# A change to a kernel

A Trainium2 kernel in raw Bass. Each change is traced through the code before it is run; then its result is given, and at the end why.

## The inputs

From the reference program:

~~~python
D_MODEL = 1024
BATCH = 1
SEQ = 256
DEPTH = 4
N_MIXERS = 3
HEAD_DIM = 64
RMS_EPS = 1e-6
NSA_HEADS = 16
NSA_GROUPS = 4
NSA_REP = NSA_HEADS // NSA_GROUPS
NSA_KV = NSA_GROUPS * HEAD_DIM
CMP_BLOCK = 32
CMP_STRIDE = 16
CMP_HIDDEN = 256
SLC_BLOCK = 64
SLC_TOPK = 16
WINDOW = 512
WIN_QBLOCK = 128
NSA_Q_CHUNK = 64
NSA_IN = NSA_HEADS * HEAD_DIM + 6 * NSA_KV + 3 * NSA_HEADS
NSA_SPLITS = [NSA_HEADS * HEAD_DIM + i * NSA_KV for i in range(7)]
MOBA_HEADS = 16
MOBA_BLOCK = 256
MOBA_TOPK = 3
MOBA_Q_CHUNK = 32
CONV_WIDTH = 3
D_FF = -(-8 * D_MODEL // (3 * 256)) * 256
DEPTH_2 = 2
MEM_LEN = 256
N_MIXERS_2 = 2
N_LAYERS_A = (DEPTH_2 + 1) // 2
N_LAYERS_B = DEPTH_2 // 2
MEM_HEADS = 4
MEM_HEAD_DIM = 128
MEM_W = MEM_HEADS * MEM_HEAD_DIM
CHUNK = 128
A_WIDTH = D_MODEL
A_GROUPS = 8
A_GROUP_DIM = A_WIDTH // A_GROUPS
MLA_HEADS = 8
Q_LORA = 512
KV_LORA = 256
NOPE_DIM = 128
ROPE_DIM = 64
V_DIM = 128
QK_DIM = NOPE_DIM + ROPE_DIM
ROPE_BASE = 10000.0
Q_BLOCK = 128
def setup_inputs(seed=0):
    out = dict(first_inputs(seed))
    for name, value in second_inputs(seed + 1).items():
        if name != "x":
            out[name + "_2"] = value
    return out
def setup_inputs(seed=0):
    import zlib
    import numpy as np
    out = dict(_drawn_inputs(seed))
    spreads = {}
    factors = {'mem_norm_g_2': 3.344,
     'mem_qn_g_2': 4.887,
     'mem_kn_g_2': 3.466,
     'a_ln_b_2': 2.711,
     'b_q_norm_g_2': 3.79,
     'b_qn_g_2': 3.256,
     'b_kn_g_2': 5.362,
     'moe_b_group_2': 3.065,
     'moe_b_expert_2': 3.12}
    for name, (base, spread) in spreads.items():
        noise = np.random.default_rng([zlib.crc32(name.encode()), seed]).standard_normal(out[name].shape)
        drawn = base * np.exp(spread * noise) if base else spread * noise
        out[name] = __import__('jax').numpy.asarray(drawn.astype(out[name].dtype))
    for name, factor in factors.items():
        out[name] = (out[name] * factor).astype(out[name].dtype)
    return out
~~~

## The kernel

This version passes the check below. Parts that the changes do not touch are left out, as marked.

~~~python
import concourse.bass as bass
from concourse import mybir
from contextlib import ExitStack
import numpy as np
def const_table():
    p = np.arange(128)
    parts, at, n = {}, {}, 0
    def add(name, a):
        nonlocal n
        parts[name] = np.broadcast_to(np.asarray(a, np.float32), (128, np.asarray(a).shape[-1]))
        at[name] = n
        n += parts[name].shape[1]
# ... lines 13 to 32 left out
NSLOT = 21
NSCR = 13824
def blocks_kernel(nc, a, out, upto=None, marks=None):
# ... lines 36 to 38 left out
    def sb(name, shape, dt=F32):
# ... lines 40 to 46 left out
    def call(f, *args, **kw):
        return lambda: f(*args, **kw)
# ... lines 49 to 66 left out
        def wait(self, *tokens):
            for t in tokens:
                if t is not None and self.met.get(t[0].name, 0) < t[1]:
                    self.met[t[0].name] = t[1]
                    self.ops.append(call(self.e.wait_ge, t[0], t[1]))
# ... lines 72 to 75 left out
        def do(self, op, *tokens):
            self.wait(*tokens)
            op = self.tagged(op)
            self.count += 1
            self.ops.append(lambda: op().then_inc(self.sem, 1))
            return (self.sem, self.count)
# ... lines 82 to 90 left out
    with ctx:
        RINGR, RING = both("RING", [128, NSLOT, 1024])
        (XH0, FH0), (XL0, FL0), (XH1, FH1), (XL1, FL1) = (both(n, [128, k, 256]) for n, k in (
            ("XH0", 8), ("XL0", 8), ("XH1", 12), ("XL1", 12)))
        XH, XL = [XH0, XH1], [XL0, XL1]
        H = sb("H", [128, 8, 256])
        G, FG = both("G", [128, 12, 256])
# ... lines 98 to 101 left out
        RC = sb("RC", [128, 2, 2])
        SQ = sb("SQ", [128, 2, 256])
# ... lines 104 to 108 left out
        SCR = sb("SCR", [128, NSCR])
        PS = ctx.enter_context(nc.psum_tensor("PS", [128, 8, 512], F32))
        pe, act, dve, pool, sp = (Queue(*n) for n in (
            ("s_pe", nc.tensor), ("s_act", nc.scalar), ("s_dve", nc.vector), ("s_pool", nc.gpsimd), ("s_sp", nc.sync)))
# ... lines 113 to 126 left out
        def section(name, j, first=0, end=None):
# ... lines 128 to 130 left out
        def raws(name, j, end=None):
# ... lines 132 to 180 left out
        free, lent, once = [(i, []) for i in range(NSLOT)], [], {}
# ... lines 182 to 198 left out
        def lend(name, tokens):
            lent.extend((i, list(tokens)) for i in group_of[name])
            pump()
        def lend_once(name, tokens):
            once[name] = None
            lent.insert(0, (group_of[name][0], list(tokens)))
            pump()
# ... lines 206 to 234 left out
        def prep_low():
            b, t = halves.pop(0)
            _, c, wh, wl = w_at[b]
# ... lines 238 to 259 left out
        def release(x, token):
            assert token[0] is pe.sem
            h, c, _, _ = w_at[x // 1024]
# ... lines 263 to 317 left out
        def vtile(xi, ks, cols, per_block, banks, x_tokens, halfway=None):
            for n, k in enumerate(ks):
# ... lines 320 to 325 left out
                end = (n + 1) % per_block == 0 or n == len(ks) - 1
# ... lines 327 to 381 left out
        x_free = {0: [], 1: []}
# ... lines 383 to 387 left out
        def split_into(xi, k, src, tokens, gain=None):
            xh, xl = XH[xi][:, k, :], XL[xi][:, k, :]
            if gain is None:
                t1 = act.do(call(act.e.activation, xh, src, ACT.Copy), *tokens, *x_free[xi])
                fill_in()
                t2 = dve.do(call(dve.e.tensor_tensor, xl, src, f32(xh), ALU.subtract), t1)
            else:
                t1 = act.do(call(act.e.activation, xh, src, ACT.Copy, scale=gain), *tokens, *x_free[xi])
# ... lines 396 to 416 left out
        def rstd_bcast(bank, mean=1024):
# ... lines 418 to 422 left out
            t1 = dve.do(call(dve.e.tensor_scalar, x, o, 1.0 / mean, 1e-6, op0=ALU.mult, op1=ALU.add), t, dve.last)
# ... lines 424 to 427 left out
        def rstd_cols(bank, dst, mean=1024):
# ... lines 429 to 435 left out
            t1 = dve.do(call(dve.e.tensor_scalar, x, PS[:, bank, 0:2], 1.0 / mean, 1e-6, op0=ALU.mult, op1=ALU.add),
# ... lines 437 to 451 left out
        def add_residual(k, o, t, bank_release=None):
            t1 = dve.do(call(dve.e.tensor_tensor, H[:, k, :], o, H[:, k, :], ALU.add), t, h_tok[k])
            h_tok[k] = t1
            return t1
        def new_h(k, gain, split=True):
# ... lines 457 to 459 left out
        def out_begin(ks, banks):
            outs = [PS[:, b, 256 * h:256 * h + 256] for b in banks for h in range(2)]
            tokens, steps = grid(1, ks, outs, x_tok[1], (True, False, True, False))
            def go():
                for b in banks:
                    pe.wait(*bank_free[b])
                for _ in steps:
                    first["n"] += 1
                    yield
            first = dict(ks=ks, outs=outs, tokens=tokens, steps=go(), banks=banks, n=0)
            return first
        def out_proj(first, banks, evict):
# ... lines 472 to 484 left out
            for m in range(8):
# ... lines 486 to 496 left out
                t1 = add_residual(m, o, t)
# ... lines 498 to 503 left out
        def ffn(i, next_gain, hook=None):
# ... lines 505 to 519 left out
            def chain(f, b, tu):
                p = f % 2
                t1, sg, t2 = temp(p, 0), temp(p, 1), temp(p, 2)
                ta = dve.do(call(dve.e.tensor_tensor, t1, PS[:, b, 0:256], rb, ALU.mult), tu, t_rb)
                ts = act.do(call(act.e.activation, sg, t1, ACT.Silu), ta)
                tb = dve.do(call(dve.e.tensor_tensor, t2, PS[:, b, 256:512], rb, ALU.mult))
# ... lines 526 to 572 left out
            for d in range(8):
                bank = 4 + d // 2
                o = PS[:, bank, 256 * (d % 2):256 * (d % 2) + 256]
                t1 = add_residual(d, o, down_tok[d | 1])
# ... lines 577 to 582 left out
        def attention(n, unit, P_at, PT_at, width, finish, causal=True, sb=(2, 3), tb=(4, 5), ob=(6, 7), fill=None,
                      free=None):
            mark("attn_" + Queue.phase[0])
            heads = len(unit(0)["heads"])
            NP = 3
# ... lines 588 to 591 left out
            fill = fill or (lambda s, i: None)
            places = lambda at, n: at if isinstance(at, list) else [SCR[:, at + width * i:at + width * i + width] for i in range(n)]
            P, PT = places(P_at, NP * heads), places(PT_at, 2 * heads)
# ... lines 595 to 597 left out
            free = lasts() if free is None else free
            p_free, t_free = [free] * NP, [free] * 2
            def A(u):
                w = unit(u)
                for h, hd in enumerate(w["heads"]):
# ... lines 603 to 605 left out
                    for i, (x, nn, l, r, s0, s1) in enumerate(ms):
                        f = call(pe.e.matmul,
                            PS[:, b, x:x + nn], l, r, start=s0, stop=s1, skip_group_check=True)
                        pe.wait(*hd.get("wait", ()))
# ... lines 610 to 733 left out
        def nsa(j):
# ... lines 735 to 752 left out
            GB = SCR[:, gate_at + 96:gate_at + 192].rearrange("p (t c) -> p t c", t=2)
# ... lines 754 to 764 left out
            tz = None
            for ap in (SCR[64:128, ks_at:ks_at + 2048].rearrange("p (g t) -> p g t", g=8)[:, 0::2, :],
# ... lines 767 to 769 left out
                tz = pool.do(call(pool.e.memset, ap, 0.0), pool.last, *prior)
# ... lines 771 to 797 left out
            for i in range(4):
# ... lines 799 to 807 left out
                if i == 1:
                    t_rc = cols_of_rb(7, rb, t_rb)
# ... lines 810 to 831 left out
            pe.wait(*blk_tok.values(), *bank_free[6])
# ... lines 833 to 928 left out
            for br, (cols, per) in enumerate(((304, 3), (256, 4))):
# ... lines 930 to 939 left out
                if br == 0:
                    t1 = act.do(call(act.e.activation, GB[:, :, :], GB[:, :, :], ACT.Exp, scale=-1.0), tg)
                    t1 = dve.do(call(dve.e.tensor_scalar, GB[:, :, :], GB[:, :, :], 1.0, None, op0=ALU.add), t1)
# ... lines 943 to 945 left out
            def fill(s, i):
# ... lines 947 to 988 left out
        def moba():
# ... lines 990 to 993 left out
            for ap in (KZ[64:128, 0::2, :], KZ[0:64, 1::2, :]):
                tz = pool.do(call(pool.e.memset, ap, 0.0), pool.last, *prior)
# ... lines 996 to 1005 left out
            t_rc = cols_of_rb(6, rb, t_rb)
# ... lines 1007 to 1026 left out
            for n in range(2):
                for tt in range(2):
                    b = 2 * n + tt
                    v_tok = act.do(call(act.e.activation, V[:, tt, 512 * n:512 * n + 512], PS[:, b, :], ACT.Copy,
                                        scale=RC[:, 0, tt:tt + 1]), vts[n], t_rc, *prior)
# ... lines 1032 to 1036 left out
            def fill(s, i):
                if s < 7 and i < 2 and s + 1 + i < 8:
                    proj(s + 1 + i, 1 - i)
                if s == 7 and i == 2:
                    out.append(out_begin(range(8), (0, 1)))
                if s >= 8:
                    for _ in range(((2, 1, 1), (1, 1, 0), (1, 0, 0))[s - 8][i]):
                        next(out[0]["steps"])
# ... lines 1045 to 1050 left out
            attention(8, unit, 8192, 8192 + 2304, 384, o_split(), fill=fill)
            return out[0], (4, 5, 6, 7)
        def conv():
# ... lines 1054 to 1056 left out
            Z = [SCR[:, 256 + 258 * i:256 + 258 * (i + 1)] for i in range(2)]
            Y = [SCR[:, 1024 + 256 * i:1280 + 256 * i] for i in range(2)]
            CC = [SCR[:, 1536 + 256 * i:1792 + 256 * i] for i in range(2)]
            for i in range(2):
                tz = pool.do(call(pool.e.memset, Z[i][:, 0:2], 0.0), pool.last, *prior)
            for d in range(8):
# ... lines 1063 to 1075 left out
                if d == 7:
                    out = [out_begin(range(8), (6, 7))]
                    for _ in range(6):
                        next(out[0]["steps"])
# ... lines 1080 to 1084 left out
                t = dve.do(call(dve.e.tensor_tensor, z[:, 2:258], u_, cc, ALU.mult), ts[1], t, tz)
# ... lines 1086 to 1136 left out
        def mem_kv():
            prior = lasts()
            kv, steps = vtiles(1, range(8), (0, 2))
            next(steps)
            rb, t_rb = rstd_bcast(7)
            refill()
            next(steps)
# ... lines 1144 to 1148 left out
            for _ in steps:
# ... lines 1150 to 1156 left out
            KM = SCR[:, 2048:3072].rearrange("p (t c) -> p t c", t=2)
            JK = SCR[:, 3072:3200]
            ss, m2, y, t0, t1 = small(0, 2, 4), small(8, 2), small(10, 2, 4), small(18, 8), small(26, 8)
            for tt in range(2):
                for h in range(4):
                    t = squares(ss[:, tt, h:h + 1], PS[:, tt, 128 * h:128 * h + 128], JK, kv[0], act.last, *prior)
# ... lines 1163 to 1167 left out
            t = inv_sqrt(small(10, 8), small(34, 8), t, (t0, t1))
# ... lines 1169 to 1176 left out
        def to_features(src, heads, dst, banks, tokens, gain=None, free=(), engines=(dve, act)):
            out_t = []
            for h in range(heads):
                b = banks[(h // 2) % len(banks)]
                if h % 2 == 0:
                    pe.wait(*bank_free[b])
                for tt in range(2):
                    t = pe.do(call(pe.e.transpose, PS[:, b, 256 * (h % 2) + 128 * tt:256 * (h % 2) + 128 * tt + 128],
                                   src[:, tt, 128 * h:128 * h + 128], ident), *tokens)
                if h % 2:
                    d = dst[:, h - 1:h + 1, :].rearrange("p h t -> p (h t)")
                    if engines[h // 2 % 2] is act:
                        t = act.do(call(act.e.activation, d, PS[:, b, :], ACT.Copy, scale=1.0 if gain is None else gain),
                                   t, *free)
                    else:
                        t = dve.do(call(dve.e.tensor_scalar, d, PS[:, b, :], 1.0 if gain is None else gain, None,
                                        op0=ALU.mult), t, *free)
                    bank_free[b] = [t]
                    out_t.append(t)
            return out_t
        def query_scales(ss, dst, n, c, mean, tokens, at):
            c2 = small(at, 2)
            x = small(at + 2, 2, n)
            xf, y0, tmp = small(at + 2, 2 * n), small(at + 2 + 2 * n, 2 * n), small(at + 2 + 4 * n, 2 * n)
            wide = lambda ap: ap.unsqueeze(2).broadcast_to([128, 2, n])
            t = dve.do(call(dve.e.tensor_tensor, c2, c, c, ALU.mult), *tokens)
            t = chain(dve, t, call(dve.e.tensor_tensor, x, ss, wide(c2), ALU.mult),
                      call(dve.e.tensor_scalar, xf, xf, 1.0 / mean, 1e-6, op0=ALU.mult, op1=ALU.add))
            t = inv_sqrt(xf, xf, t, (y0, tmp))
            t = dve.do(call(dve.e.tensor_scalar, xf, xf, -float(mean) ** -0.5, None, op0=ALU.mult), t)
            return dve.do(call(dve.e.tensor_tensor, dst, x, wide(c), ALU.mult), t)
        def mem_queries(i, banks, vt, QM, QT, tbanks, free):
            g = small(318, 1)
            tg = dve.do(call(dve.e.tensor_tensor, g, prm("mem_qn", i), prm("mem_kn", i), ALU.mult), *free)
            ta = act.do(call(act.e.activation, QM[:, 0, :], PS[:, banks[0], :], ACT.Copy), vt, *free)
            td = dve.do(call(dve.e.tensor_copy, QM[:, 1, :], PS[:, banks[1], :]), vt)
            bank_free[banks[0]], bank_free[banks[1]] = [ta], [td]
            def turned():
                return to_features(QM, 4, QT, tbanks, [ta, td, tg], gain=g)
            return [ta, td], turned
        def mem_scales(QM, JK, tokens, r, t_r, at):
            ss, ns = small(at, 2, 4), small(at + 8, 2, 4)
            for tt in range(2):
                for h in range(4):
                    ts = squares(ss[:, tt, h:h + 1], QM[:, tt, 128 * h:128 * h + 128], JK[:, 0:128], act.last, *tokens)
            return ns, query_scales(ss, ns, 4, r, 128, [ts, t_r], at + 18)
        def mem_attention(QT, tq, ns, tn, P_at, PT_at, fill, **more_):
            def unit(u):
                return dict(heads=[dict(
                    score=[(0, 256, QT[:, u, 0:128], MEMK[:, u, :], True, True),
                           (256, 256, QT[:, u, 128:256], MEMK[:, u, :], True, True)],
                    wait=(*tq, *mem["k"]), scale=(ns[:, 0, u:u + 1], ns[:, 1, u:u + 1]), gate=None,
                    v=[MEMV[:, kb, 128 * u:128 * u + 128] for kb in range(2)])], o=u, first=True, last=True, extra=None)
            pe.wait(mem["v"])
            dve.wait(tn)
            attention(4, unit, P_at, PT_at, 512, o_split(8), causal=False, fill=fill, **more_)
        MEM_FIRST = (8, 9, 10, 11, 0, 1, 2, 3, 4, 5, 6, 7)
        def gmlp(KM, t_km):
# ... lines 1235 to 1239 left out
            QM = SCR[:, 8192:9216].rearrange("p (t c) -> p t c", t=2)
            QT = SCR[:, 9216:10240].rearrange("p (h t) -> p h t", h=4)
            JK = SCR[:, 10240:10752]
            prior = lasts()
            lend_once("av0", prior)
            vs, steps = vtiles(0, range(8), (4, 6))
            next(steps)
            refill()
            rb, t_rb = rstd_bcast(2)
            next(steps)
            refill()
            next(steps)
            mem["k"] = to_features(KM, 4, MEMK, (0, 1), [t_km], free=prior)
            refill()
            next(steps)
            t_rc = cols_of_rb(3, rb, t_rb)
            refill()
            for n in range(2):
                for tt in range(2):
                    b = 4 + 2 * n + tt
                    tv = act.do(call(act.e.activation, VV[:, tt, 512 * n:512 * n + 512], PS[:, b, :], ACT.Gelu,
                                     scale=RC[:, 0, tt:tt + 1]), vs[n], t_rc, *prior)
# ... lines 1262 to 1285 left out
            tq, turned = mem_queries(0, (0, 1), vt, QM, QT, (0, 1), prior)
            tu = [None] * 8
            def u_tile(k):
# ... lines 1289 to 1294 left out
                if k == 7:
                    done_with(0, t)
                    lend("x0", [t])
                    lend("g", [tu[k]])
                    lend("norm", [tu[k]])
# ... lines 1300 to 1302 left out
            tqt = turned()
            ns, tn = mem_scales(QM, JK, [*tq, *prior], RC[:, 0, :], t_rc, 0)
            u_tile(1)
            def fill(s, i):
                if i == 0 and s < 6:
                    u_tile(2 + s)
                if (s, i) == (2, 2):
                    lend("xe", [t_vn[1]])
                    lend_once("oe", [t_vn[1]])
            st["ahead"] = 5
            P = [flat(x[:, 2 * i:2 * i + 2, :]) for i in range(3) for x in (FH1, FL1)]
            mem_attention(QT, tqt, ns, tn, P[0:3], P[3:5], fill, sb=(0, 1), tb=(4, 5), ob=(6, 7), free=x_free[1])
            x_free[1] = [pe.last, act.last, dve.last]
            for k in range(8):
                tu[k] = act.do(call(act.e.activation, U[:, k, :], U[:, k, :], ACT.Gelu), tu[k])
            first = out_begin(MEM_FIRST, (2, 3))
            pe.wait(mem["ws"])
            dve.wait(mem["bs"])
            def mix(gi):
# ... lines 1322 to 1329 left out
                t = dve.do(call(dve.e.tensor_tensor, tmp3, PS[:, b, 0:256].rearrange("p (n t) -> p n t", n=2), bs,
                                ALU.add), t, *([x_tok[1][gi - 4]] if gi >= 4 else [*tqt, tn]))
# ... lines 1332 to 1336 left out
            for k in range(8):
                next(first["steps"])
# ... lines 1339 to 1342 left out
                if k == 5:
                    lend_once("av1", [pe.last])
            return first, (4, 5, 6, 7)
        def mla(rest_of_moe):
            st["ahead"] = 8
            x_free[1] = reclaim("x1")
# ... lines 1349 to 1351 left out
            S = lambda at, n: SCR[:, at:at + n]
            QNT = S(0, 2048).rearrange("p (h t) -> p h t", h=8)
            QRT = S(2048, 1024).rearrange("p (h t) -> p h t", h=4)
            KNT = S(3072, 2048).rearrange("p (h t) -> p h t", h=8)
            KZR = S(5120, 2048).rearrange("p (h t) -> p h t", h=8)
            VT = S(7168, 2048).rearrange("p (t c) -> p t c", t=2)
            QM = S(0, 1024).rearrange("p (t c) -> p t c", t=2)
            QT = S(1024, 1024).rearrange("p (h t) -> p h t", h=4)
            CQ = S(5632, 1024).rearrange("p (t c) -> p t c", t=2)
            CKV = S(6656, 512).rearrange("p (t c) -> p t c", t=2)
            QI = S(7168, 1024).rearrange("p (t h c) -> p t h c", t=2, h=8)
            QIf = S(7168, 1024).rearrange("p (t c) -> p t c", t=2)
            QR = S(8192, 1024).rearrange("p (t h c) -> p t h c", t=2, h=8)
            QRf = S(8192, 1024).rearrange("p (t c) -> p t c", t=2)
            QN = S(9216, 2048).rearrange("p (t c) -> p t c", t=2)
            KR = S(11264, 128).rearrange("p (t c) -> p t c", t=2)
            KRR = S(11392, 128).rearrange("p (t c) -> p t c", t=2)
            X0H, X0L = (x[:, :, :].rearrange("p k t -> p (k t)") for x in (FH0, FL0))
            KT = X0H.rearrange("p (t c) -> p t c", t=2)
            KRH = X0L[:, 0:1024].rearrange("p (t h c) -> p t h c", t=2, h=8)
            KRf = X0L[:, 0:1024].rearrange("p (t c) -> p t c", t=2)
            TAB = [FG[:, i, :].rearrange("p (w t c) -> p w t c", w=4, t=2) for i in range(2)]
            JK = FG[:, 3:5, :].rearrange("p k t -> p (k t)")
            prior = lasts()
            TT = lambda o, x, y, op: call(dve.e.tensor_tensor, o, x, y, op)
            flat2 = lambda ap: ap.rearrange("p k t -> p (k t)")
            gp = small(46, 1)
            t_gp = dve.do(TT(gp, prm("qn_nope"), prm("kn_nope"), ALU.mult), *prior)
# ... lines 1380 to 1386 left out
            next(steps)
# ... lines 1388 to 1394 left out
            t_tab = rope_tables(TAB, FG[:, 2, :], FG[:, 5, :], prior)
            next(steps)
            refill(3)
            r = RC[:, 0, :]
            t_rc = rstd_cols(6, r)
# ... lines 1400 to 1408 left out
            for tt in range(2):
                t1 = squares(ss1[:, tt, 1:2], CKV[:, tt, :], JK[:, 0:256], t_kr, act.last, *prior)
                t1 = squares(ss1[:, tt, 2:3], KR[:, tt, :], JK[:, 0:64], act.last)
            next(steps)
            latent(4, [t_kr], 6)
            t_ckv_read = latent(5, [t_kr], 7)
            refill(3)
            next(steps)
            done_with(0, zs[1])
            x0_free = list(x_free[0])
            tok = {}
            def up(name, ks, banks, dst, free, n=2):
                pe.wait(*bank_free[banks[0]], *bank_free[banks[1]])
                t = vtile(1, ks, 512, 2, banks, x_tok[1])
                fill_in()
                a_ = act.do(call(act.e.activation, dst[:, 0, :], PS[:, banks[0], :], ACT.Copy), t, *free)
                d_ = dve.do(call(dve.e.tensor_copy, dst[:, 1, :], PS[:, banks[1], :]), t, *free)
                bank_free[banks[0]], bank_free[banks[1]] = [a_], [d_]
                tok[name] = [a_, d_]
                tok[name, "pe"] = t
                refill(n)
            tcq = [dve.do(call(dve.e.tensor_copy, CQ[:, 0, :], PS[:, 0, :]), zs[0], *prior),
                   act.do(call(act.e.activation, CQ[:, 1, :], PS[:, 1, :], ACT.Copy), zs[0], *prior)]
            bank_free[0], bank_free[1] = tcq[0:1], tcq[1:2]
            tq, turned = mem_queries(1, (3, 4), zs[1], QM, QT, (3, 4), prior)
            up("k0", (4, 5), (2, 5), KT[:, :, 0:512], x0_free, 0)
            latent(0, tcq, 0)
            latent(1, tcq, 1)
            refill(1)
            up("k1", (4, 5), (6, 7), KT[:, :, 512:1024], x0_free, 0)
            latent(2, tcq, 0)
            t_cq_read = latent(3, tcq, 1)
# ... lines 1441 to 1449 stand in the diff
            def pool_squares(src, scratch, *tokens):
                return pool.do(call(pool.e.tensor_tensor, scratch, src, src, ALU.mult), pool.last, *tokens)
# ... lines 1452 to 1460 stand in the diff
                x1, x2 = src[:, :, 0:32], src[:, :, 32:64]
                strict = lambda: [q.last] if q is pool else []
                for i, xx in enumerate((x1, x2, x1, x2)):
# ... lines 1464 to 1474 stand in the diff
            one = lambda o, x, s1, o0: call(dve.e.tensor_scalar, o, x, s1, None, op0=o0)
            cq, ckv = small(42, 2), small(44, 2)
            def latent_factors():
                t = dve.do(TT(r2, r, r, ALU.mult), t_rc, t1)
                t = chain(dve, t, TT(x, ss1[:, :, 0:2], wide(r2, 2), ALU.mult),
                          one(x[:, :, 0:1], x[:, :, 0:1], 1.0 / 512, ALU.mult),
                          one(x[:, :, 1:2], x[:, :, 1:2], 1.0 / 256, ALU.mult), one(xf, xf, 1e-6, ALU.add))
                t = inv_sqrt(xf, xf, t, (y0, tmp))
                t = dve.do(TT(c, x, wide(r, 2), ALU.mult), t)
                dve.do(call(dve.e.tensor_copy, cq.unsqueeze(2), c[:, :, 0:1]), t)
                tok["c"] = dve.do(call(dve.e.tensor_copy, ckv.unsqueeze(2), c[:, :, 1:2]), t)
# ... lines 1486 to 1492 stand in the diff
                          TT(kx, kx, wide(ky, 8), ALU.add),
                          call(dve.e.tensor_scalar, kxf, kxf, 1.0 / 192, 1e-6, op0=ALU.mult, op1=ALU.add))
                t = inv_sqrt(kxf, kxf, t, (k0, k1))
                tok["f"] = chain(dve, t, TT(fk, kx, wide(ckv, 8), ALU.mult), TT(fr, kx, wide(r, 8), ALU.mult))
            def scale_keys(tt):
                k3 = KT[:, tt, :].rearrange("p (h c) -> p h c", h=8)
                tok["kt", tt] = dve.do(TT(k3, k3, fk[:, tt, :].unsqueeze(2).broadcast_to([128, 8, 128]), ALU.mult),
# ... lines 1500 to 1517 stand in the diff
                                         *tok["qn0"], *tok["qn1"])
            v = []
            def value(n, bb):
                pe.wait(*bank_free[bb[0]], *bank_free[bb[1]])
                v.append((bb, vtile(1, (4, 5), 512, 2, bb, x_tok[1])))
                refill()
            def values(n):
                bb, t = v[n]
                for tt in range(2):
                    tok["v"] = act.do(call(act.e.activation, VT[:, tt, 512 * n:512 * n + 512], PS[:, bb[tt], :], ACT.Copy,
                                           scale=ckv[:, tt:tt + 1]), t, tok["c"], *tok["qrt"])
                    bank_free[bb[tt]] = [tok["v"]]
            tz, first = [], []
            def rotary_keys(pr):
                b = 6 + pr % 2
                pe.wait(*bank_free[b])
                for tt in range(2):
                    t = pe.do(call(pe.e.transpose, PS[:, b, 128 * tt:128 * tt + 128], KRf[:, tt, 128 * pr:128 * pr + 128],
                                   ident), tok["kr"])
                for hh in range(2):
                    rows = slice(64 * hh, 64 * hh + 64)
                    if pr % 2:
                        tz.append(act.do(call(act.e.activation, KZR[rows, 2 * pr + hh, :], PS[rows, b, 0:256], ACT.Copy), t,
                                         tok["z"]))
                    else:
# ... lines 1543 to 1599 stand in the diff
                           (0, 128, QRT[:, u // 2, 0:128], KZR[:, u, 0:128], False, True),
# ... lines 1601 to 1610 stand in the diff
                if i == 2:
                    if s >= 4:
                        next(first["steps"])
                    refill(1)
            st["ahead"] = 4
            P = [S(9216 + 384 * i, 384) for i in range(4)] + [flat(SQ[:, :, :])[:, 0:384]]
            attention(8, unit, P[0:3], P[3:5], 384, o_split(), sb=(0, 1), fill=fill2)
            return first, (4, 5, 6, 7)
        def rope_tables(TAB, R1, R2, prior):
            pf = small(0, 2)
            A, N, NH, TMP = (R1[:, 64 * i:64 * i + 64] for i in range(4))
            ang = A.rearrange("p (t i) -> p t i", t=2)
            SIN, COS = R2[:, 0:64], R2[:, 64:128]
            two_pi = 2 * np.pi
            C1 = 6.28125
            C2 = float(np.floor((two_pi - C1) * 2 ** 20) / 2 ** 20)
            C3 = float(two_pi - C1 - C2)
            M = 12582912.0
            t = dve.do(call(dve.e.tensor_copy, pf, POSI[:, :]), t_pos, *prior)
            for tt in range(2):
                t = dve.do(call(dve.e.tensor_scalar, ang[:, tt, :], cst("inv", 32), pf[:, tt:tt + 1], None,
# ... lines 1632 to 1645 left out
            for tab, name in zip(TAB, ("qn_rope", "kn_rope")):
# ... lines 1647 to 1653 left out
        def out_proj_moe(li, first, banks):
# ... lines 1655 to 1660 left out
            out_proj(first, banks, evict)
        def overflow(li, CW, POSX, t_flag, prior):
            q = {n: Queue(f"s_over{li}_{n}", e) for n, e in (("sp", nc.sync), ("pe", nc.tensor), ("act", nc.scalar),
# ... lines 1664 to 1730 left out
            for n, main in (("sp", sp), ("pe", pe), ("act", act), ("dve", dve)):
                q[n].wait(*ends)
                def emit(n=n, e=main.e, ops=q[n].ops):
                    with e.register(f"over{li}_{n}") as flag:
# ... lines 1735 to 1740 left out
        def moe(li):
            XN = SCR[:, 2048:4096].rearrange("p (t c) -> p t c", t=2)
            XE = [SCR[:, x:x + 1024].rearrange("p (k s) -> p k s", k=8) for x in (7168, 0)]
            S = [SCR[:, 8192 + 256 * i:8448 + 256 * i].rearrange("p (t s) -> p t s", t=2) for i in range(2)]
# ... lines 1745 to 1751 left out
            lend("x1", x_free[1])
            u, w, loaded = next_raw()
            pe.wait(loaded, *bank_free[0])
            for k in range(8):
                if k == 5:
                    t_rc = rstd_cols(5, RC[:, 0, :])
# ... lines 1758 to 1763 left out
            for tt in range(2):
                for kk in range(2):
# ... lines 1766 to 1770 left out
                    x = act.do(call(act.e.activation, XN[:, tt, 512 * kk:512 * kk + 512], PS[:, b, :], ACT.Copy,
                                    scale=r[:, tt:tt + 1]), t, t_rc, *prior)
# ... lines 1773 to 1775 left out
            lend("hg", [t_turned])
# ... lines 1777 to 1785 left out
            TT = lambda o, x, y, op: call(dve.e.tensor_tensor, o, x, y, op)
# ... lines 1787 to 1792 left out
            t = t_rc
# ... lines 1794 to 1799 left out
            q1, o1, o2, E2, ip, mk = (new(2, 32) for _ in range(6))
# ... lines 1801 to 1804 left out
            steps = [RED(m1, le, ALU.max), TT(el4(q1), le, over(m1), ALU.is_equal),
                     STT(q1, q1, -100.0, iota(32), ALU.mult, ALU.add), RED(i1, el4(q1), ALU.min),
                     TT(el4(o1), el4(q1), over(i1), ALU.is_equal), STT(el4(E2), el4(o1), -2e30, le, ALU.mult, ALU.add),
                     RED(m2, el4(E2), ALU.max), TT(el4(q2), el4(E2), over(m2), ALU.is_equal)]
            between = [RED(gm, lg, ALU.max), TT(eq, lg, wide(gm, 4), ALU.is_equal),
                       STT(eq, eq, -100.0, iota(4), ALU.mult, ALU.add), RED(gi, eq, ALU.min),
                       TT(sel, eq, wide(gi, 4), ALU.is_equal),
                       STT(el4(ip), over(sel), -1000.0, el4(iota(32)), ALU.mult, ALU.add)]
            tg = t
            for n, op in enumerate(steps):
# ... lines 1815 to 1817 left out
                if n == 1:
                    t_d4 = dve.do(TT(d4, lg, wide(gm, 4), ALU.subtract), tg)
                    t_ge = act.do(call(act.e.activation, d4, d4, ACT.Exp), t_d4)
            t_o1 = dve.do(TT(el4(o1), el4(o1), over(sel), ALU.mult), tg)
            t = chain(dve, t, STT(q2, q2, -100.0, ip, ALU.mult, ALU.add), RED(i2, q2, ALU.min),
                      TT(o2, q2, wide(i2, 32), ALU.is_equal))
            dve.wait(t_o1)
            t_mk = dve.do(TT(mk, o1, o2, ALU.add), t)
# ... lines 1826 to 1833 left out
            t_px = dve.do(TT(POSX, E2, PS[:, 5, 0:64].rearrange("p (t e) -> p t e", t=2), ALU.add), t_px, t_pos2)
# ... lines 1835 to 1837 left out
            def weights_and_flag():
                for tt in range(2):
                    t_cnt = pe.do(call(pe.e.matmul, PS[:, 6, 0:32], ones, mk[:, tt, :], start=tt == 0, stop=tt == 1))
                t = dve.do(TT(d8, m2, m1, ALU.subtract))
                t = chain(dve, t, TT(d8, d8, sel, ALU.mult), RED(dd, d8, ALU.add))
# ... lines 1843 to 1845 left out
                t = chain(dve, t_e, STT(den, dd, 1.0, gs, ALU.add, ALU.mult), call(dve.e.reciprocal, w1, den),
                          TT(w2, w1, dd, ALU.mult))
                t1 = dve.do(TT(o1, o1, wide(w1, 32), ALU.mult), t)
                t2 = dve.do(TT(o2, o2, wide(w2, 32), ALU.mult))
                tk["cw"] = dve.do(TT(CW, o1, o2, ALU.add), t1, t2)
# ... lines 1851 to 1853 left out
            def places(g):
# ... lines 1855 to 1859 left out
                t = dve.do(TT(v(S[i]), io, px, ALU.is_equal), t_px, tk.get(("gather", g - 2)), tk.get(("turn", g - 2)),
                           dve.last)
                tk["S", g] = t
                def weighted():
                    tk["SW", g] = dve.do(TT(v(SW[i]), v(S[i]), cw, ALU.mult), t, tk["cw"])
                return weighted
            def gather_steps(g):
                for hf in range(2):
                    pe.wait(*bank_free[hf])
                    for k in range(4):
                        o = PS[:, hf, 128 * k:128 * k + 128]
                        for tt in range(2):
                            t = pe.do(call(pe.e.matmul, o, XN[:, tt, 128 * (4 * hf + k):128 * (4 * hf + k) + 128],
                                           S[g % 2][:, tt, :], start=tt == 0, stop=tt == 1, skip_group_check=True),
                                      tk["S", g], *t_xn)
# ... lines 1875 to 1885 left out
            def gather(g):
                for _ in gather_steps(g):
                    pass
            def gate_up(g):
                pe.wait(*bank_free[2])
                for k in range(8):
                    if (g, k) == (0, 1):
                        next(first_tokens, None)
# ... lines 1894 to 1910 left out
                ts = act.do(call(act.e.activation, SG[i], PS[:, 2, 0:256], ACT.Silu), t, tk.get(("av", g - 2)))
                tk["av", g] = dve.do(TT(AV[i], SG[i], PS[:, 2, 256:512], ALU.mult), ts, tk.get(("turn", g - 2)))
                bank_free[2] = [tk["av", g]]
            def turn_(g):
# ... lines 1915 to 1923 left out
                ta = act.do(call(act.e.activation, AT[i].rearrange("p k s -> p (k s)"), PS[:, 5, 0:256], ACT.Copy), t,
                            tk.get(("down", g - 2)))
                tk["sw", g] = dve.do(call(dve.e.tensor_copy, SWT[i], PS[:, 5, 256:512]), ta, tk.get(("comb", g - 2)))
                tk["at", g] = ta
                bank_free[5] = [tk["sw", g]]
            def down(g):
                i = g % 2
                pe.wait(tk["at", g])
                for n in range(2):
# ... lines 1933 to 1948 left out
                    if n:
                        t2 = dve.do(call(dve.e.tensor_copy, d, PS[:, 3 + n, :]), t, tk.get(("comb", g - 2)))
                    else:
                        t2 = act.do(call(act.e.activation, d, PS[:, 3 + n, :], ACT.Copy), t, tk.get(("comb", g - 2)))
# ... lines 1953 to 1955 left out
            def combine(g, fs=range(4)):
                i = g % 2
                pe.wait(tk["sw", g])
                for f in fs:
# ... lines 1960 to 1966 left out
                    t2 = dve.do(TT(h2, PS[:, b, :], h2, ALU.add), t, h_tok[2 * f], h_tok[2 * f + 1])
# ... lines 1968 to 1977 left out
            next(first_tokens)
            for g in range(8):
# ... lines 1980 to 1990 left out
                next(down_steps)
                next(down_steps)
                if g == 7:
                    break
                next(down_steps, None)
# ... lines 1996 to 2005 left out
            if li == 0:
                x_free[0] = reclaim("x0")
# ... lines 2008 to 2010 left out
            next(down_steps, None)
# ... lines 2012 to 2038 left out
        def program():
            start_layer("norm_mix", 0)
            for i in range(4):
                mark(f"in{i}")
                first, banks = nsa(i // 3) if i % 3 == 0 else moba() if i == 1 else conv()
# ... lines 2044 to 2060 left out
            first, banks = gmlp(KM, t_km)
# ... lines 2062 to 2070 left out
            first, banks = mla(rest_of_moe)
# ... lines 2072 to 2082 left out
        with nc.Block() as block:
            @block.sync
            def _(e):
# ... lines 2086 to 2088 left out
            def _(e):
# ... lines 2090 to 2092 left out
            def _(e):
# ... lines 2094 to 2096 left out
            def _(e):
# ... lines 2098 to 2100 left out
            def _(e):
# ... lines 2102 to 2161 left out
        first = by_steps(np.concatenate([part(0), part(1)], 1))
# ... lines 2163 to 2174 left out
    first = by_steps(np.concatenate([x["conv_w_in"][0][:, 1024 * i:1024 * i + 128] for i in (1, 2, 0)], 1))
# ... lines 2176 to 2220 left out
def kernel(**inputs):
# ... lines 2222 to 2226 left out
    args = {n: nc.dram_tensor(n, v.shape, _mybir.dt.from_np(v.dtype), kind="ExternalInput").ap()
# ... lines 2228 to 2233 left out
~~~

## The check

Each version is built for the chip and then run in the instruction-level simulator with its race detector on. The run must end, and the outputs must be finite and agree with the reference within bounds. A version can fail by a data race, a semaphore race, a deadlock, NaN or inf, wrong values, a read of memory that it has not written, or a refusal by the build. The simulator fills memory that was never written with NaN and refuses most reads of bytes that still belong to an earlier tile. The race detector takes semaphore waits and drains, with what follows from them, as order. Queue order serves between TensorE's matmuls and transposes, except in the row-tile case below; on another engine it does not order a compute instruction's write after an earlier compute instruction's read, whatever the distance. It also counts as data races, when nothing orders them, two engines on one PSUM bank and 32-partition quadrant, reads included; two matmuls from different row tiles of one tiling mode into one bank and quadrant; and two Pool instructions in which different Q7 cores both read or both write the same 16 partitions, the cores being counted from each operand's start partition. A wait on an engine's compute instruction covers its earlier compute instructions. Most reads of SBUF or PSUM bytes last written under another tensor's name are refused, padding included.

## Change 1, to the kernel above

~~~diff
--- before.py
+++ after.py
@@ -1441,9 +1441,9 @@
             refill(1)
             tqt = turned()
             refill(1)
+            ns, tn = mem_scales(QM, JK, tq, r, t_rc, 50)
             for tt in range(2):
                 t1 = squares(ss1[:, tt, 0:1], CQ[:, tt, :], JK, *tcq, act.last, *prior)
-            ns, tn = mem_scales(QM, JK, tq, r, t_rc, 50)
             ssn, ssr, ssq, ssk = small(128, 2, 8), small(144, 2, 8), small(160, 2, 8), small(176, 2, 8)
             fk, fr = small(192, 2, 8), small(208, 2, 8)
             nsq = small(224, 2, 8)
@@ -1452,9 +1452,9 @@
             def reduce_heads(dst, scratch, n, t):
                 return dve.do(call(dve.e.tensor_reduce, dst, scratch.rearrange("p (h c) -> p h c", c=n), AX.X, ALU.add), t)
             t_sk = [pool_squares(KT[:, tt, :], S(3072 + 1024 * tt, 1024), *tok["k0"], *tok["k1"], *prior) for tt in range(2)]
-            for tt in range(2):
-                t_ssk = reduce_heads(ssk[:, tt, :], S(3072 + 1024 * tt, 1024), 128, t_sk[tt])
-            up("qr", range(4), (0, 1), QIf, prior)
+            def key_squares():
+                for tt in range(2):
+                    tok["ssk"] = reduce_heads(ssk[:, tt, :], S(3072 + 1024 * tt, 1024), 128, t_sk[tt])
             def rotate(q, dst, src, heads, tab, tt, scratch, tokens):
                 p = [x[:, 0:heads, :] for x in scratch]
                 w = [tab[:, i, tt, :].unsqueeze(1).broadcast_to([128, heads, 32]) for i in range(4)]
@@ -1464,11 +1464,14 @@
                     t = q.do(call(q.e.tensor_tensor, p[i], xx, w[i], ALU.mult), *tokens, *strict())
                 q.do(call(q.e.tensor_tensor, dst[:, :, 0:32], p[0], p[1], ALU.subtract), t)
                 return q.do(call(q.e.tensor_tensor, dst[:, :, 32:64], p[2], p[3], ALU.add), t, *strict())
-            RT = [[X0L[:, 1024 + 256 * i:1280 + 256 * i].rearrange("p (h c) -> p h c", h=8) for i in range(4)],
+            RT = [[S(11520 + 64 * i, 64).rearrange("p (h c) -> p h c", h=2) for i in range(4)],
                   [S(5632 + 256 * i, 256).rearrange("p (h c) -> p h c", h=8) for i in range(4)]]
-            t_sr = [pool_squares(QIf[:, tt, :], S((5120, 6656)[tt], 512), *tok["qr"], t_ckv_read, t1) for tt in range(2)]
-            rot = [rotate(pool, QR[:, tt], QI[:, tt], 8, TAB[0], tt, RT[1], [*tok["qr"], t_tab, t_cq_read, t1])
-                   for tt in range(2)]
+            t_sr, rot = [], []
+            def query_rotary():
+                for tt in range(2):
+                    t_sr.append(pool_squares(QIf[:, tt, :], S((5120, 6656)[tt], 512), *tok["qr"], t_ckv_read, t1))
+                for tt in range(2):
+                    rot.append(rotate(pool, QR[:, tt], QI[:, tt], 8, TAB[0], tt, RT[1], [*tok["qr"], t_tab, t_cq_read, t1]))
             r2, x, y0, tmp, c = small(24, 2), small(26, 2, 2), small(30, 4), small(34, 4), small(38, 2, 2)
             xf = small(26, 4)
             wide = lambda ap, n: ap.unsqueeze(2).broadcast_to([128, 2, n])
@@ -1486,7 +1489,7 @@
             def key_factors():
                 c2, kx, ky = small(240, 2), small(242, 2, 8), small(258, 2)
                 kxf, k0, k1 = small(242, 16), small(260, 16), small(276, 16)
-                dve.wait(t_ssk)
+                dve.wait(tok["ssk"])
                 t = dve.do(TT(c2, ckv, ckv, ALU.mult), tok["c"])
                 t = chain(dve, t, TT(kx, ssk, wide(c2, 8), ALU.mult),
                           TT(ky.unsqueeze(2), ss1[:, :, 2:3], r2.unsqueeze(2), ALU.mult),
@@ -1500,18 +1503,14 @@
                                        tok["f"], *tok["k0"], *tok["k1"], *t_sk)
             def key_rotary(tt):
                 tr = rotate(dve, KRR[:, tt, :].unsqueeze(1), KR[:, tt, :].unsqueeze(1), 1, TAB[1], tt,
-                            [y[:, 4 * tt:4 * tt + 1, :] for y in RT[0]], [t_tab, *x0_free, t1])
+                            [y[:, tt:tt + 1, :] for y in RT[0]], [t_tab, *x0_free, t1])
                 tok["kr"] = dve.do(TT(KRH[:, tt], KRR[:, tt, :].unsqueeze(1).broadcast_to([128, 8, 64]),
                                       fr[:, tt, :].unsqueeze(2).broadcast_to([128, 8, 64]), ALU.mult), tr, tok["f"])
-            latent_factors()
-            up("qn0", range(4), (2, 5), QN[:, :, 0:512], prior)
-            up("qn1", range(4), (3, 4), QN[:, :, 512:1024], prior)
             def rotary_squares():
                 for tt in range(2):
-                    t = reduce_heads(ssr[:, tt, :], S((5120, 6656)[tt], 512), 64, t_sr[tt])
+                    tok["ssr"] = reduce_heads(ssr[:, tt, :], S((5120, 6656)[tt], 512), 64, t_sr[tt])
                 for ap in (KZR[64:128, 0::2, :], KZR[0:64, 1::2, :]):
-                    tok["z"] = pool.do(call(pool.e.memset, ap, 0.0), pool.last, t)
-                tok["ssr"] = t
+                    tok["z"] = pool.do(call(pool.e.memset, ap, 0.0), pool.last, tok["ssr"])
             def query_squares(tt):
                 for h in range(8):
                     tok["ssn"] = squares(ssn[:, tt, h:h + 1], QN[:, tt, 128 * h:128 * h + 128], JK[:, 0:128], act.last,
@@ -1543,57 +1542,50 @@
                         tz.append(dve.do(call(dve.e.tensor_copy, KZR[rows, 2 * pr + hh, :], PS[rows, b, 0:256]), t, tok["z"]))
                 bank_free[b] = tz[-2:]
                 tok["krt"] = t
+            def scales():
+                t = dve.do(TT(ssq, ssn, ssr, ALU.add), tok["ssn"], tok["ssr"])
+                tok["nsq"] = query_scales(ssq, nsq, 8, cq, 192, [t, tok["c"]], 242)
+            def queries(n, banks, engines=(dve, act)):
+                tok["qnt", n] = to_features(QN[:, :, 512 * n:512 * n + 512], 4, QNT[:, 4 * n:4 * n + 4, :], banks,
+                                            [*tok[f"qn{n}"], t_gp], gain=gp, free=[*tqt, tn], engines=engines)
+            def keys(n, banks):
+                tok["knt", n] = to_features(KT[:, :, 512 * n:512 * n + 512], 4, KNT[:, 4 * n:4 * n + 4, :], banks,
+                                            [tok["kt", 0], tok["kt", 1]], free=[tok["ssk"]])
+            def rotary_queries(banks):
+                tok["qrt"] = to_features(QRf, 4, QRT, banks, rot, free=prior)
+            def begin():
+                first.append(out_begin(MEM_FIRST, (2, 3)))
+            def step():
+                next(first[0]["steps"])
+            def lend_g():
+                lend("g", [act.last, dve.last, pool.last])
+            def lend_av0():
+                lend_once("av0", [pe.last, act.last, dve.last])
+            plan = {
+                (0, 0): [(latent_factors,), (up, "qr", range(4), (0, 1), QIf, prior), (query_rotary,)],
+                (0, 1): [(key_squares,), (key_factors,)],
+                (1, 0): [(up, "qn0", range(4), (6, 7), QN[:, :, 0:512], prior)],
+                (2, 0): [(up, "qn1", range(4), (0, 1), QN[:, :, 512:1024], prior), (scale_keys, 0)],
+                (3, 0): [(value, 0, (6, 7)), (scale_keys, 1), (queries, 0, (0, 1))],
+                (4, 0): [(rotary_queries, (0, 1)), (values, 0), (query_squares, 0), (key_rotary, 0), (rotary_squares,),
+                         (key_rotary, 1)],
+                (4, 2): [(value, 1, (6, 7)), (keys, 0, (0, 1))],
+                (5, 0): [(query_squares, 1), (lend_g,), (begin,), (step,)],
+                (6, 0): [(scales,), (values, 1), (rotary_keys, 0), (step,)],
+                "end": [(rotary_keys, 1), (step,), (lend_av0,)]}
             def fill(s, i):
-                if (s, i) == (0, 0):
-                    tok["qnt"] = to_features(QN[:, :, 0:512], 4, QNT[:, 0:4, :], (0, 1), [*tok["qn0"], t_gp], gain=gp,
-                                             free=[*tqt, tn], engines=(act, act))
-                    value(0, (6, 7))
-                    key_factors()
-                if (s, i) == (1, 0):
-                    tok["qrt"] = to_features(QRf, 4, QRT, (0, 1), rot, free=prior)
-                    values(0)
-                    scale_keys(0)
-                if (s, i) == (2, 0):
-                    value(1, (6, 7))
-                    scale_keys(1)
-                    query_squares(0)
-                    rotary_squares()
-                if (s, i) == (3, 0):
-                    tok["knt"] = to_features(KT[:, :, 0:512], 4, KNT[:, 0:4, :], (0, 1), [tok["kt", 0], tok["kt", 1]])
-                    values(1)
-                    key_rotary(0)
-                    query_squares(1)
-                    key_rotary(1)
-                    lend("g", [act.last, dve.last, pool.last])
-                if (s, i) == (4, 0):
-                    tok["knt"] += to_features(KT[:, :, 512:1024], 4, KNT[:, 4:8, :], (0, 1), [])
-                    tok["qnt"] += to_features(QN[:, :, 512:1024], 4, QNT[:, 4:8, :], (0, 1), tok["qn1"], gain=gp)
-                    t = dve.do(TT(ssq, ssn, ssr, ALU.add), tok["ssn"], tok["ssr"])
-                    lend_once("av0", [pe.last, act.last, dve.last])
-                    rotary_keys(0)
-                    tok["nsq"] = query_scales(ssq, nsq, 8, cq, 192, [t, tok["c"]], 242)
-                if (s, i) == (5, 0):
-                    rotary_keys(1)
-                    rotary_keys(2)
-                if (s, i) == (5, 2):
-                    first.append(out_begin(MEM_FIRST, (2, 3)))
-                    next(first[0]["steps"])
-                if (s, i) == (6, 0):
-                    rotary_keys(3)
-                    next(first[0]["steps"])
-            X1 = [flat2(x[:, 2 * i:2 * i + 2, :]) for i in (0, 1) for x in (FH1, FL1)]
+                for f, *args in plan.get((s, i), ()):
+                    f(*args)
             st["ahead"] = 6
-            mem_attention(QT, tqt, ns, tn, X1[0:3], [X1[3], flat2(FH1[:, 6:8, :])], fill, sb=(2, 3), tb=(4,), ob=(5,),
-                          free=[tok["qn1", "pe"]])
+            x1_free = x_free[1]
+            P = [X0L[:, 1024:1536], X0L[:, 1536:2048]] + [flat2(x[:, 6:8, :]) for x in (FH1, FL1)] + [flat2(SQ[:, :, :])]
+            mem_attention(QT, tqt, ns, tn, P[0:3], P[3:5], fill, sb=(2, 3), tb=(4,), ob=(5,),
+                          free=[*x0_free, *x1_free, t_rc])
             x_free[1] = [pe.last, act.last, dve.last]
             lend("mem", x_free[1])
-            lend("x0", [pe.last, pool.last, dve.last])
-            first = first[0]
-            for _ in range(2):
-                next(first["steps"])
+            for f, *args in plan["end"]:
+                f(*args)
             refill()
-            pe.wait(tok["v"], *tz, *tok["qnt"], *tok["qrt"], *tok["knt"])
-            dve.wait(tok["nsq"])
             def unit(u):
                 return dict(heads=[dict(
                     score=[(0, 128, QNT[:, u, 0:128], KNT[:, u, 0:128], True, False),
@@ -1601,10 +1593,22 @@
                            (128, 256, QNT[:, u, 128:256], KNT[:, u, :], True, False),
                            (128, 256, QRT[:, u // 2, 128:256], KZR[:, u, :], False, True)],
                     scale=(nsq[:, 0, u:u + 1], nsq[:, 1, u:u + 1]), gate=None,
+                    wait=(*tok["qnt", u // 4], *tok["qrt"], *tok["knt", u // 4], *tz[0:2 * (u // 2 + 1)]),
                     v=[VT[:, kb, 128 * u:128 * u + 128] for kb in range(2)])], o=u, first=True, last=True, extra=None)
+            dve.wait(tok["nsq"])
+            pe.wait(tok["v"])
+            first = first[0]
+            plan2 = {
+                (0, 0): [(queries, 1, (6, 7))],
+                (1, 0): [(keys, 1, (6, 7))],
+                (2, 0): [(rotary_keys, 2)],
+                (2, 2): [(rotary_keys, 3)]}
             def fill2(s, i):
+                for f, *args in plan2.get((s, i), ()):
+                    f(*args)
                 if (s, i) == (4, 0):
                     lend("xe", [pe.last])
+                    lend("x0", [pe.last, pool.last, dve.last, act.last])
                 if (s, i) == (8, 0):
                     lend_once("oe", [pe.last])
                     lend_once("av1", [pe.last])
~~~

### Trace

1. Hunks in order.
 - `mem_scales` moves ahead of the CQ squares (JK, smalls from 50).
 - The key reduction becomes `key_squares`; `up("qr")` leaves that spot.
 - `RT[0]` moves from X0L 1024:2048 to SCR 11520:11776; `t_sr` and `rot` become lists filled by `query_rotary`.
 - `key_factors` waits `tok["ssk"]`; `key_rotary` indexes RT[0] by `tt`; `qn0`, `qn1` and `latent_factors` go into the fill.
 - A `plan` drives the first attention. Its P/PT move to X0L 1024:2048, FH1/FL1[6:8] and SQ.
 - `lend_av0` goes to "end"; `queries(1)`, `keys(1)` and `rotary_keys(2)`, `(3)` go into the second attention on banks 6 and 7. `lend("x0")` moves to (4, 0) of `fill2`.

2. Does the `mem_scales` move upset JK or `t1`? Both users are ScalarE squares that wait `act.last`, so JK writes stay ordered. `t1` is now a later ScalarE token and still follows the CKV, KR and CQ reads. `query_rotary` waits `t_ckv_read`, `t_cq_read` and `t1` before pool overwrites 5120:7168. This closes.

3. Is RT[0] legal? Four pieces of 64 columns viewed as (2, 32) fill 11520:11776, above KRR's end at 11520 and below NSCR 13824. `y[:, tt:tt + 1, :]` gives each `tt` its own bytes, and each is written by the multiplies before the subtract and add.

4. First attention, banks: sb (2,3), tb 4, ob 5.
 - The plan uses (0,1) for qr, (6,7) for qn0, (0,1) for qn1, (6,7) for value 0, then (0,1) for transposes.
 - `up`, `value` and `to_features` each wait `bank_free` and set it at eviction.
 - `value(1, (6, 7))` at (4,2) follows `values(0)` at (4,0), which sets both banks free.
 - `rotary_keys(0)` on bank 6 follows `values(1)` at (6,0), and `rotary_keys(1)` on bank 7 comes later still.
 - `begin` takes (2,3) at (5,0), and `go` waits `bank_free`. The attention's own updates of those entries are left out.

5. Are names written before they are read? `tok["c"]` comes from (0,0), `tok["ssk"]` and `tok["f"]` from (0,1). `scale_keys` runs at (2,0) and (3,0), before `keys(0)` at (4,2). `rot` is filled at (0,0) and read at (4,0). `tok["ssr"]` and both `tok["ssn"]` precede `scales` at (6,0). `tz[0:2]` exists before `unit(0)`. Weight consumers keep the order qr, qn0, qn1, value 0, value 1, output projection.

6. Overlaps in SCR.
 - VT 7168:9216 covers QI and QR. `values(0)` follows `rotary_queries` and waits `tok["qrt"]`, whose transposes waited `rot`, later on pool than both reads of QI.
 - KNT 3072:5120 covers the key squares; `keys` is freed by `tok["ssk"]`.
 - QNT 0:1024 covers QM, freed by `tqt` and `tn`. QNT 1024:2048 covers QT; `queries(1)` evicts after transposes that follow every QT score on the TensorE queue.

7. New P/PT. X0L 1024:2048 is outside KRH's 0:1024 and is freed by `x0_free`. FH1/FL1[6:8] lie outside the latents' k 0..5 and outside the o_split range starting at 8, freed by `x1_free`. SQ is two by 256, giving 512 columns. Its earlier reader is presumably the statistic behind `t_rc`; that line is left out.

8. Second attention: P starts at 9216 in steps of 384, while QN is 9216:11264. `queries(1)` at (0,0) reads 9728:10240 and 10752:11264.
 - P[0] is 9216:9600, which is untouched.
 - P[1] is 9600:9984 and does overlap. If unit 1 is scored in step 1, the first write of P[1] waits a matmul issued after the transposes, and that wait covers them.
 - P[2] follows likewise; PT 10368:10752 misses the second half.
 So the attention's own buffers close, given one unit per step.

9. The rest of QN's second half, 10752:11264, has another possible owner: the lent slots. The old code read
 `tok["qnt"] += to_features(QN[:, :, 512:1024], ...)`
 and, two statements later,
 `lend_once("av0", [pe.last, act.last, dve.last])`.
 The new order is `"end": [(rotary_keys, 1), (step,), (lend_av0,)]`, then `(0, 0): [(queries, 1, (6, 7))]` in `fill2`. The lend now precedes the last TensorE read of QN. Where is av0?

10. `group_of` is left out, so only its uses place it. `gmlp` lends av0 at once with `prior`, while it uses QT to 10240 and JK 10240:10752; av0 is therefore free of those. The old mla could lend it only after work of its own, so av0 meets bytes mla used. With P and PT occupying 9216:10752 after the old lend, those bytes would lie in 10752:11520: QN's tail, KR or KRR. KR and KRR were finished at the old (3,0), where `g` was lent. The later lend, with `pe.last` among its tokens, fits QN's tail, read by TensorE and ScalarE. A 1024-column ring-sized slot from 10752 ends at 11776.

11. Followed on: `lend_once` does `lent.insert(0, (group_of[name][0], list(tokens)))` then `pump()`. The recorded tokens are those at "end". A weight DMA into the slot would wait only on them, while the transposes of `QN[:, :, 512:1024]` for `tt` = 1 are issued later and wait `tok["qn1"]` and `t_gp`. Nothing printed makes the DMA wait for those transposes or the reverse. The Trainium skill, on DMA, gives the completion semaphore as the ordering a kernel author has. DMA write against TensorE read would be unordered.

12. Remaining places. `lend("x0")` at `fill2` (4,0) follows `keys(1)` and `rotary_keys(3)`, the last readers of KT and KRf. `lend_g` follows both `key_rotary` calls and the last JK squares. `rotary_keys(2)` at (2,0) and `(3)` at (2,2) use banks 6 and 7, the default `ob`. They set `bank_free`, but whether the PV matmuls wait it per unit is left out. Output steps: 3 before, 7 in `fill2`, 10 of 12; the drain is left out.

13. Weighing: most moves close on tokens. The lend of av0 ahead of `queries(1)` is the one order the printed lines reverse without a replacement, though its address is inferred. If av0 covers QN's tail, the race detector should meet a DMA write against the transposes before any wrong value is compared. The forecast is a data race, with a pass possible should av0 lie elsewhere.

Verdict before the run: it fails with a data race (chance of passing: 39 in 100).

### Result

The version failed with a data race.

~~~text
RaceCondition: Single-core race (core 0)
WRITE(SCR) without proper synchronization with prior op READ(SCR) which is PE instruction #11662, but this WRITE is only synchronized with PE instructions through #11644. The current op is SDMA packets on HWDGE queue of SP (qSPDynamicHW) engines 0,1,2,3,4,5,6,7,8,9,10,11,12,13,14,15 (#691 on engine 0).
Prior Instruction I-15883 :  PE Matmult out=[dt.float32@PS_set+3200:[[4096, 128], [1, 128]]] in=[dt.float32@CST_set:[[865, 128], [1, 128]], dt.float32@SCR_set+10752:[[13824, 128], [1, 128]]] start_tensor_calc=True stop_tensor_calc=True is_transpose=True tile_size=(128, 128) tile_position=(0, 0)  update:S[s_pe]++1
Current Instruction I-1492 :  SP DMACopy wait:S[s_act]>=1322 out=[dt.float32@SCR_set+10752:[[13824, 128], [1, 1024]]] in=[dt.float32@moe_set+26214400:[[1024, 128], [1, 1024]]] queue=qSPDynamicHW mode=Copy oob_is_err=True cce_op=AluOpType.bypass single_packet=False ant_dge_precooked=True  update:S[s_slot39]+=16
~~~

## Trying a fix

Steps 9 to 11 found this fault. The DMA writes `SCR` 10752:11776, the av0 slot they placed; instruction #11662 is the `tt` = 1 transpose in `queries(1)`, into `PS` column 3200, bank 6. The lend's tokens reach only #11644. The lend must follow those transposes.

~~~diff
--- before.py
+++ after.py
@@ -1573,5 +1573,5 @@
                 (5, 0): [(query_squares, 1), (lend_g,), (begin,), (step,)],
                 (6, 0): [(scales,), (values, 1), (rotary_keys, 0), (step,)],
-                "end": [(rotary_keys, 1), (step,), (lend_av0,)]}
+                "end": [(rotary_keys, 1), (step,)]}
             def fill(s, i):
                 for f, *args in plan.get((s, i), ()):
@@ -1600,5 +1600,5 @@
             first = first[0]
             plan2 = {
-                (0, 0): [(queries, 1, (6, 7))],
+                (0, 0): [(queries, 1, (6, 7)), (lend_av0,)],
                 (1, 0): [(keys, 1, (6, 7))],
                 (2, 0): [(rotary_keys, 2)],
~~~

`lend_av0` now samples `pe.last`, `act.last` and `dve.last` after all eight transposes of `queries(1)` and both evictions, so the DMA is ordered behind the read of 10752:11264. `KR`, `KRR` and `RT[0]` were finished earlier. The later lend may change which weight takes which slot, and the left-out pump could turn that into a deadlock. A later race in the second attention may also have been hidden. The small shift makes a pass more likely. Chance of passing: 73 in 100.

The patched version passed the check.

The pass confirms that `lend_av0` behind `queries(1)` orders the slot's write after the reads; the patched version was not run on a chip. The patch cures the fault. It gives up only the earlier lend of av0, by one fill step of the second attention, and keeps the rest of the change. It does not show which weight block takes the slot: the pump is left out, and the forecast said as much only as a risk.

## Why change 1 failed

The rule comes from the checker's message: a write needs synchronization with the earlier read. `lend_once` stores tokens that exist when it is called. Before the change the transposes of QN's second half stood ahead of the lend, so `pe.last` covered them.

The Trainium skill's DMA page puts any semaphore wait on the issuing sequencer before dispatch. A chip could be harmed: weight bytes could land in QN before TensorE reads them. Not run on a chip.

The trace in hindsight. The forecast was right. Steps 9 to 11 decided it, and they hold.

Step 4 is loose in one place: `value` only waits `bank_free`, and `values` sets it, as that step's next line has it.

Step 10 inferred the slot from uses of av0, since `group_of` is left out; the message confirms the address. Step 8 assumed one unit per step, step 7 presumed SQ's reader, and steps 4 and 12 left `attention`'s bank bookkeeping open. The failing run settles the av0 address only; the patched version's pass shows no fault in the other doubts in the simulator.

To carry over. When reads of a buffer are moved later, find every call that lends that buffer's bytes to DMA and check that its tokens cover the last moved read, or something ordered after it. A token such as `pe.last` covers only what that engine was given before the call, and what is ordered before that.
